# A change to a kernel

A Trainium2 kernel in Tile. Each change is traced through the code before it is run; then its result is given, and at the end why.

## The inputs

From the reference program:

~~~python
D_MODEL = 1024
BATCH = 1
SEQ = 512
DEPTH = 2
DEC_BATCH = 8
DEC_SEQ = 1
PAST_LEN = 2048
PAGE_SIZE = 128
N_A_LAYERS = DEPTH // 2
N_B_LAYERS = DEPTH - N_A_LAYERS
POOL_WINDOWS = (2, 4, 8, 16)
N_POOL_GROUPS = len(POOL_WINDOWS)
POOL_GROUP = D_MODEL // N_POOL_GROUPS
POOL_BUF = max(POOL_WINDOWS) - 1
N_HEADS = 16
N_KV = 4
HPG = N_HEADS // N_KV
HEAD_DIM = D_MODEL // N_HEADS
ROT_DIM = HEAD_DIM // 4
ROPE_THETA = 500000.0
L_CMP = 32
STRIDE = 16
CMP_PARTS = L_CMP // STRIDE
CMP_HIDDEN = 2 * HEAD_DIM
L_SEL = 64
SEL_RATIO = L_SEL // STRIDE
N_SEL = 16
WINDOW = 512
N_BRANCH = 3
D_FF = 4 * D_MODEL
NSA_QBLOCK = 32
RMS_EPS = 1e-6
NEG_INF = -1e30
FORCE_SCORE = 1e9
kernel_name = 'yoco_pool_nsa_step'
_drawn_inputs = setup_inputs
def setup_inputs(seed: int = 0) -> dict:
    key = jax.random.key(seed)
    ks = jax.random.split(key, 24)
    f32 = jnp.float32
    n_pages = PAST_LEN // PAGE_SIZE
    n_used = DEC_BATCH * n_pages
    n_pool = n_used + max(1, n_used // 4)
    win_buf = min(WINDOW, PAST_LEN)
    def nrm(k, shape, s=1.0):
        return jax.random.normal(k, shape, f32) * s
    page_table = jax.random.permutation(ks[6], n_pool)[:n_used].reshape(DEC_BATCH, n_pages).astype(jnp.int32)
    return {
        'x_prompt': nrm(ks[0], (BATCH, SEQ, D_MODEL)),
        'x_sample': nrm(ks[1], (DEC_BATCH, DEC_SEQ, D_MODEL)),
        'state_pool': nrm(ks[2], (N_A_LAYERS, DEC_BATCH, POOL_BUF, D_MODEL)),
        'cache_cmp_kv': nrm(ks[3], (n_pool, PAGE_SIZE, 2, N_KV, HEAD_DIM)),
        'cache_sel_kv': nrm(ks[4], (n_pool, PAGE_SIZE, 2, N_KV, HEAD_DIM)),
        'state_win_kv': nrm(ks[5], (DEC_BATCH, win_buf, 2, N_KV, HEAD_DIM)),
        'page_table': page_table,
        'norm_mix': 1.0 + nrm(ks[7], (DEPTH, D_MODEL), 0.05),
        'norm_ffn': 1.0 + nrm(ks[8], (DEPTH, D_MODEL), 0.05),
        'pool_w': nrm(ks[9], (N_A_LAYERS, N_POOL_GROUPS, POOL_GROUP, POOL_GROUP), POOL_GROUP ** -0.5),
        'pool_scale': 1.0 + nrm(ks[10], (N_A_LAYERS, D_MODEL), 0.1),
        'w_qg': nrm(ks[11], (N_B_LAYERS, D_MODEL, N_HEADS * HEAD_DIM + N_HEADS * N_BRANCH), D_MODEL ** -0.5),
        'w_o': nrm(ks[12], (N_B_LAYERS, N_HEADS * HEAD_DIM, D_MODEL), (N_HEADS * HEAD_DIM) ** -0.5),
        'norm_kv': 1.0 + nrm(ks[13], (D_MODEL,), 0.05),
        'w_kv': nrm(ks[14], (D_MODEL, N_BRANCH * 2 * N_KV * HEAD_DIM), D_MODEL ** -0.5),
        'cmp_pe': nrm(ks[15], (L_CMP, 2, HEAD_DIM), 0.1),
        'cmp_w1': nrm(ks[16], (2, L_CMP, HEAD_DIM, CMP_HIDDEN), (L_CMP * HEAD_DIM) ** -0.5),
        'cmp_w2': nrm(ks[17], (2, CMP_HIDDEN, HEAD_DIM), CMP_HIDDEN ** -0.5),
        'mlp_up': nrm(ks[18], (DEPTH, D_MODEL, D_FF), D_MODEL ** -0.5),
        'mlp_down': nrm(ks[19], (DEPTH, D_FF, D_MODEL), D_FF ** -0.5),
        'norm_final': 1.0 + nrm(ks[20], (D_MODEL,), 0.05),
    }
def setup_inputs(seed=0):
    import zlib
    import numpy as np
    out = dict(_drawn_inputs(seed))
    spreads = {}
    factors = {'cache_sel_kv': 3.282, 'cmp_pe': 3.359}
    for name, (base, spread) in spreads.items():
        noise = np.random.default_rng([zlib.crc32(name.encode()), seed]).standard_normal(out[name].shape)
        drawn = base * np.exp(spread * noise) if base else spread * noise
        out[name] = __import__('jax').numpy.asarray(drawn.astype(out[name].dtype))
    for name, factor in factors.items():
        out[name] = (out[name] * factor).astype(out[name].dtype)
    return out
~~~

## The kernel

This version passes the check below. Parts that the changes do not touch are left out, as marked.

~~~python
import concourse.bass as bass
import concourse.tile as tile
from concourse import mybir
from concourse.bass import ds
F32 = mybir.dt.float32
F32R = mybir.dt.float32r
BF16 = mybir.dt.bfloat16
I32 = mybir.dt.int32
AF = mybir.ActivationFunctionType
OP = mybir.AluOpType
AX = mybir.AxisListType
PSUM = bass.MemoryType.PSUM
# ... lines 13 to 17 left out
CT = 8
# ... lines 19 to 44 left out
    def __init__(self, eng, cost, run, after=(), bufs=(), due=1e9, lag=0.2, bias=0.0):
        self.bias = bias
        self.eng, self.cost, self.run, self.due, self.lag = eng, cost, run, due, lag
        self.after, self.bufs, self.end = [o for o in after if o], bufs, None
        for b in bufs:
            b.users.append(self)
def emit(ops, rings, taken=()):
# ... lines 52 to 64 left out
    def start(o):
# ... lines 66 to 71 left out
        for b in o.bufs:
            old = turns[b.kind]
            if b in old:
                continue
            x = len(old) + want.get(b.kind, 0) - rings[b.kind]
            want[b.kind] = want.get(b.kind, 0) + 1
            if x >= 0:
                for u in old[x].users:
# ... lines 80 to 110 left out
    after = None
# ... lines 112 to 114 left out
def trunk(tc, a, o):
# ... lines 116 to 501 left out
            V.scalar_tensor_tensor(d[:, :, 0:T], s[:, :, 16:], 1.0 / w, u[:, :, 16:16 + T], op0=OP.mult, op1=OP.subtract)
            r = pu.tile([P, 2, DB], F32, name="wr", bufs=1)
            V.tensor_reduce(r, us[:, c, :, 16 - w:], axis=AX.X, op=OP.add)
            V.scalar_tensor_tensor(d[:, :, T:], r, 1.0 / w, u[:, :, 16 + T:], op0=OP.mult, op1=OP.subtract)
        return ([lambda: rows(0), lambda: rows(1)] + [lambda lev=lev: level(lev) for lev in range(gi + 1)]
                + [means, lambda: (S.activation(xn[:, c, 0], box["d"], AF.Copy), lo_of(xn[:, c, 1], box["d"], xn[:, c, 0]))])
    def mm_tile():
        return st["mm"].tile([P, 2, 512], F32, name="mm", bufs=2)
    st["mm"] = pmm
    def gemm_job(w, xs, post, koff=0, m=128, load=True, kind="w"):
        box = {}
        def pe():
            box["ps"] = mm_tile()
            gemm(box["ps"], w, xs() if callable(xs) else xs, koff, m)
        extra = dict(loads=[(kind, w.load)], prep=w.split, free_prep={kind: 1}) if load else {}
        posts = post if isinstance(post, list) else [post]
        return Job(pe=pe, post=[f and (lambda f=f: f(box["ps"])) for f in posts], **extra)
    pool_w = [W(a["pw"][i]) for i in range(2)]
    def pool_post(ct):
        def post(ps):
            V.scalar_tensor_tensor(halves(h[:, ct]), view(ps), gv[:, 6, ct:ct + 1], halves(h[:, ct]), op0=OP.mult, op1=OP.add)
        return post
    def pool_unit(ct):
        gi = ct // 2
        xs = (lambda: [(xn[:, 2 * gi + k, 0], xn[:, 2 * gi + k, 1]) for k in range(2)])
        j = gemm_job(pool_w[ct // 4], xs, pool_post(ct), koff=2 * (ct % 4), load=(ct % 4 == 0))
        if ct % 2:
            j.post.append(lambda: [f for c in (ct - 1, ct) for f in (scaled(2, c), sq_acc(c))])
        return j
    def consts():
        V.tensor_copy(masks, cst[:, 256:640])
        V.tensor_copy(identb, ident)
    def squares(cts):
        for c in cts:
            t = pu.tile([P, 2, 16 + T], F32, name="ws", bufs=2) if c < 2 else pu.tile([P, 2, NT], F32, name="wd", bufs=2)
            S.activation(t[:, :, 0:NT], h[:, 2 * c:2 * c + 2], AF.Square)
            first_sq.append(t)
    jobs.append(pe_bias(0))
    jobs[-1].prep = lambda: split_w1(0)
    units = iter([pool_unit(ct) for ct in range(CT)])
    steps = iter([lambda: squares((0, 1)), lambda: squares((2, 3))] + [f for gi in range(4) for f in pool_steps(gi)])
    for c in LAYER:
        if c == "K":
            jobs += take(1)
        elif c == "n":
            jobs.append(first_norm())
        elif c == "u":
            jobs.append(next(units))
        else:
            p, f = jobs[-1].post, next(steps)
            if isinstance(p, list):
                p.append(f)
            else:
                jobs[-1].post = lambda p=p, f=f: (p and p(), f())
    def open_f():
        consts()
        close("pu")
        pool("pf")
    def mlp_jobs(l, filler, done, before=lambda: None):
        ap, kind = {}, "w2" if l else "w"
        def open_a():
            ap["p"] = pool("ap")
            if l:
                open_x()
        at = {}
        def up_post(f):
            def post(ps):
                r = tmp()
                V.scalar_tensor_tensor(halves(r), view(ps), 0.0, halves(rn), op0=OP.max, op1=OP.mult)
                t = ap["p"].tile([P, 2, NT], F32R, name="at", bufs=8)
                S.activation(t[:, 0], r, AF.Square)
                V.tensor_mul(r, r, r)
                lo_of(t[:, 1], r, t[:, 0])
                at[f] = t
            return post
        def down_post(q, ct):
            def post(ps):
                V.tensor_add(halves(h[:, ct]), halves(h[:, ct]), view(ps))
                if q == 3:
                    done(ct)
            return post
        js, units = [], []
        for q in range(4):
            if l and q:
                js += [j for i in range(4) for j in seven_jobs(q, i, at, ap)]
            for f in range(8 if not (l and q) else 0):
                js.append(gemm_job(W(a["up"][l, 8 * q + f]), xpairs, up_post(8 * q + f), kind=kind))
                if not l and q in (1, 2):
                    js[-1].after = lambda x=("wink", "winv")[q - 1], b=f: S.dma_start(o[x][b], a_in[x][b])
                if q == f == 0:
                    js[-1].post.insert(0, None)
                    js[-1].after = lambda: (before(), open_a())
                    units.append(js[-1])
                    js.append(norm_job())
                else:
                    units.append(js[-1])
                if l and 1 <= f <= 4:
                    units[-1].post[0] = lambda x=units[-1].post[0], ct=2 * f - 2: (x(), [normed(c) for c in (ct, ct + 1)])
                js += filler()
            for ct in range(CT):
                xs = (lambda q=q: [(at[8 * q + k][:, 0], at[8 * q + k][:, 1]) for k in range(8)])
                if l and q == 3:
                    continue
                js.append(gemm_job(W(a["down"][l, q, ct]), xs, down_post(q, ct), kind=kind))
                units.append(js[-1])
                if l and not q and ct < 7:
                    js[-1].post[0] = lambda x=js[-1].post[0], ct=ct: (x(), moving(ct))
                js += filler()
        if l:
            js.append(Job(hook=open_z))
            js += last_quarter(xs)
        else:
            steps = [sum_steps(n) for n in range(48)]
            for j, old, new in zip(units[4:], [()] + steps, [x[:1] for x in steps] + [()]):
                j.post.append(lambda fs=(*old[1:], *new[:1]): [f() for f in fs])
        js.append(Job(hook=lambda: close(*["wz"] * l, "ap")))
        return js
    def sum_steps(n):
        pair, j = divmod(n, 4)
        box = {}
        def load():
            box["w"] = pools["pf"][1].tile([P, 2, 2, 128], F32, name="sraw", bufs=1)
            src = a["up"][1, 8 + 2 * pair:10 + 2 * pair].rearrange("f p (h j) n -> p f h j n", h=2)[:, :, :, j]
            for f in range(2):
                G.dma_start(box["w"][:, f], src[:, f])
        def add():
            w, x = box["w"], pools["pf"][1].tile([P, 4, 128], F32, name="sout", bufs=1)
            box["x"] = x
            V.tensor_tensor(x[:, 0], w[:, 1, 0], w[:, 1, 1], op=OP.add)
            V.tensor_tensor(x[:, 1], w[:, 0, 0], w[:, 1, 0], op=OP.subtract)
            V.tensor_tensor(x[:, 2], x[:, 0], w[:, 0, 0], op=OP.subtract)
            V.tensor_tensor(x[:, 3], w[:, 0, 1], x[:, 2], op=OP.subtract)
        def store():
            G.dma_start(sums[pair].rearrange("p (s j) n -> p s j n", j=4)[:, :, j], box["x"])
        return load, add, store
    sv = {}
    def open_x():
        xs = pool("xs")
        sv["X"] = xs.tile([P, 7, 2, 4, NH], F32R, name="X")
        sv["xt"] = con.tile([P, CT, NT], F32, name="h")
        sv["n"] = 0
    def open_z():
        close("xs")
        pool("wz")
    def normed(ct):
        V.scalar_tensor_tensor(sv["xt"][:, ct], h[:, ct], gv[:, 3, ct:ct + 1], rn, op0=OP.mult, op1=OP.mult)
    def moving(i):
        x = sv["xt"].rearrange("p (k c) (h n) -> p k h c n", k=2, h=2)
        B = [[x[:, k, i] for i in range(2)] for k in range(2)]
        if i == 3:
            V.tensor_tensor(B[0][0], B[0][1], B[0][0], op=OP.subtract)
        elif i == 4:
            V.tensor_tensor(B[0][1], B[1][1], B[0][1], op=OP.subtract)
        elif i == 5:
            V.tensor_tensor(B[1][1], B[1][1], B[0][0], op=OP.subtract)
        elif i == 6:
            V.tensor_tensor(B[1][0], B[1][0], B[1][1], op=OP.subtract)
        src = (B[0][0], B[1][0], B[1][1], B[0][0], B[0][1], B[1][1], B[1][0])[i]
        S.activation(sv["X"][:, i, 0], src, AF.Copy)
        lo_of(sv["X"][:, i, 1], src, sv["X"][:, i, 0])
    def ring():
        n = sv["n"]
        sv["n"] += 1
        if n % 4 < 2:
            return [wp.tile([P, 8, 128], F32R, name=x, bufs=2) for x in ("whi", "wlo")]
        if n == 2:
            sv["dead"] = con.tile([P, 4, 2, NT], F32R, name="h").rearrange("p t z n -> p t (z n)")
        return [sv["dead"][:, 2 * (n % 4 - 2) + i, 0:1024].rearrange("p (k n) -> p k n", n=128) for i in range(2)]
    def seven_jobs(q, i, at, ap):
        f = 8 * q + 2 * i
        box = {}
        class D:
            def __init__(self, src, n=8):
                self.src, self.n = src, n
            def load(self):
                self.raw = wp.tile([P, 8, 128], F32, name="wraw", bufs=3)
                nc.sync.dma_start(self.raw[:, 0:self.n], self.src)
            def split(self):
                if self.n == 8:
                    self.hi, self.lo = ring()
                else:
                    self.hi, self.lo = (pools["xs"][1].tile([P, 4, 128], F32R, name=x) for x in ("dhi", "dlo"))
                S.activation(self.hi, self.raw[:, 0:self.n], AF.Copy)
                lo_of(self.lo, self.raw[:, 0:self.n], self.hi)
        s_ = sums[4 * (q - 1) + i].rearrange("p (g k) n -> p g k n", g=2)
        S13, A1, S24, A22 = D(s_[:, 0]), D(a["up"][1, f]), D(s_[:, 1]), D(a["up"][1, f + 1][:, 4:8], 4)
        def small(name):
            return pools["xs"][1].tile([P, NH], F32, name=name)
        def times(w, k0, x, out, first=True, last=True):
            for k in range(4):
                for wt, part in ((w.hi, 0), (w.hi, 1), (w.lo, 0)):
                    TE.matmul(out, wt[:, k0 + k], sv["X"][:, x, part, k], start=(first and k == 0 and wt is w.hi and part == 0),
                              stop=(last and k == 3 and wt is w.lo), skip_group_check=True)
        def pe5():
            t, u = mm_tile(), None
            box["c"], box["a"] = t[:, 0, 0:NH], t[:, 1, 0:NH]
            times(S13, 0, 3, box["c"])
# ... lines 699 to 749 left out
    def last_quarter(xs):
# ... lines 751 to 771 left out
        def norm(i):
# ... lines 773 to 788 left out
            steps = [lambda c=c: rows(c) for c in range(0, CT, 2)]
            return Job(pe=pe, post=[lambda: (post(), [f() for f in steps])] if i else [post] + steps)
# ... lines 791 to 955 left out
    for x, d in zip(k, KV_LATER):
# ... lines 957 to 978 left out
    def q_steps(t):
# ... lines 980 to 991 left out
        def new():
# ... lines 993 to 1001 left out
        return evac, turn, high, new, low
    def q_post(t):
        evac, turn, high, new, low = q_steps(t)
        return [lambda ps: (evac(ps), turn(V if Q_ROPE[t] else G)), lambda ps: (high(0), high(1), new()), lambda ps: (low(0), low(1))]
# ... lines 1006 to 1131 left out
    for x, d in zip(qs[:-1], Q_LATER):
# ... lines 1133 to 1461 left out
    def attend(wos):
        ops = []
        def op(eng, cost, run, after=(), bufs=(), **kw):
            ops.append(Op(eng, cost, run, after, bufs, **kw))
            return ops[-1]
        def last_queries():
            _, turn, high, new, low = last_q
            x = op("DVE", 4.0, lambda: None)
            x = op("DVE", 1.2, lambda: turn(V), [x], lag=0.3)
            ends = [op("POOL", 0.53, new, [x])]
# ... lines 1472 to 1478 left out
        taken, pbuf, before, turn = [], {}, None, {}
# ... lines 1480 to 1521 left out
        def pe_op(w, cost, run, after=(), bufs=(), **kw):
# ... lines 1523 to 1547 left out
        new = op("DVE", 0.26, post, [a], [tok])
        tok = Buf("sv")
        pe, copy, steps = sc_imp()
        a = pe_op(0.5, 0.43, pe, [cs], [tok])
        imp = a = op("DVE", 0.4, copy, [a], [tok])
        for f, cost in zip(steps, (0.9, 1.07, 1.07, 1.5, 1.07, 1.4)):
# ... lines 1554 to 1576 left out
        wsc = soft(2, [maxes[8], maxes[9], new])
        for c in range(8):
            keys(c)
        ssc = soft(1, [maxes[c] for c in range(8)] + [new])
# ... lines 1581 to 1755 left out
~~~

## The check

Each version is built for the chip and then run in the instruction-level simulator with its race detector on. The run must end, and the outputs must be finite and agree with the reference within bounds. A version can fail by a data race, a semaphore race, a deadlock, NaN or inf, wrong values, a read of memory that it has not written, or a refusal by the build. The simulator fills memory that was never written with NaN and refuses most reads of bytes that still belong to an earlier tile. Tile gives a tile its slot at its first write; tiles of one tag take their slots in the order in which the code first writes them, while other ready work may be reordered; a deadlock over slots is found when the kernel is built. The race detector takes semaphore waits and drains, with what follows from them, as order. Queue order serves between TensorE's matmuls and transposes, except in the row-tile case below; on another engine it does not order a compute instruction's write after an earlier compute instruction's read, whatever the distance. It also counts as data races, when nothing orders them, two engines on one PSUM bank and 32-partition quadrant, reads included; two matmuls from different row tiles of one tiling mode into one bank and quadrant; and two Pool instructions in which different Q7 cores both read or both write the same 16 partitions, the cores being counted from each operand's start partition. A wait on an engine's compute instruction covers its earlier compute instructions. Most reads of SBUF or PSUM bytes last written under another tensor's name are refused, padding included.

## Change 1, to the kernel above

~~~diff
--- before.py
+++ after.py
@@ -582,9 +582,9 @@
             return post
         js, units = [], []
         for q in range(4):
-            if l and q:
+            if l and q > 9:
                 js += [j for i in range(4) for j in seven_jobs(q, i, at, ap)]
-            for f in range(8 if not (l and q) else 0):
+            for f in range(8):
                 js.append(gemm_job(W(a["up"][l, 8 * q + f]), xpairs, up_post(8 * q + f), kind=kind))
                 if not l and q in (1, 2):
                     js[-1].after = lambda x=("wink", "winv")[q - 1], b=f: S.dma_start(o[x][b], a_in[x][b])
~~~

### Trace

1. The diff, in order.
   - `if l and q > 9:` makes the `seven_jobs` branch dead for q = 0..3. Gone are 3 × 4 calls, with their reads of `sums` and `sv["X"]`, their `D` weights, and the `ring()` calls that create `sv["dead"]`.
   - `for f in range(8):` now also runs for l = 1, q = 1, 2, 3. That adds 24 `gemm_job`s on `a["up"][1, 8q+f]`, kind "w2", PSUM tag "mm", tile tag "at", 24 more `filler()` calls, and the `normed` wrapping at f = 1..4.

2. Which blocks does l = 1 cover now? q = 0 gives at[0..7], q = 1 gives at[8..15], q = 2 gives at[16..23], q = 3 gives at[24..31]. The down jobs read `at[8 * q + k]` for k = 0..7, with q bound as a default. `xs` is set before the `continue`, so `last_quarter(xs)` holds q = 3 and reads at[24..31]. Every key is written by `up_post` before its reader.

3. Are the weights for q ≥ 1 stored plainly? `D(a["up"][1, f])` loads a whole [P, 8, 128] block with f = 8q + 2i, and `a["up"][1, f + 1][:, 4:8]` serves as A22. `sum_steps` forms A21+A22, A11-A21 and so on from the same array, into `sums`, never back into `a["up"]`. So blocks 8..31 are raw weights, just as q = 0 takes them. The direct product computes what the seven products combine to, and is not less accurate.

4. Is the moving operand still right for q = 1? `xpairs` serves l = 0 through all four quarters, and q = 0 of l = 1. `down_post` writes only `h` for q < 3; `moving` writes `xt` and `X`. No printed line between q = 0 and `last_quarter` of l = 1 writes `xn`. The definition of `xpairs` and parts of the allocation are left out. `up_post` multiplies by `rn`, which `normed` reads but does not change.

5. Does the repeated `normed` do harm? At q = 1, f = 1 it writes `sv["xt"][:, 0]` and `[:, 1]` from an `h` that down of q = 0 has altered. Readers of `xt` are the `moving(ct)` calls, wrapped only where `not q and ct < 7`, so the last is `moving(6)` in q = 0. Those come earlier in code, and Tile places waits for the ScalarE reads before the VectorE rewrite. Values for q ≥ 1 land where nothing printed reads them. `h` is only read there, so the residual stays.

6. Does the wrapping hit the right job? For q ≥ 1 the branch `else: units.append(js[-1])` precedes it, so `units[-1]` is the fresh up job, with post[0] its own function. The None insertion happens only at `q == f == 0`. Closed.

7. Slots of "at": bufs = 8. at[8] takes the slot of at[0] after the eight down jobs of q = 0, all written earlier in code; q = 3 likewise follows down of q = 2. No later tile is needed by an earlier reader, so no slot cycle arises. Layer 0 has the same sequence from the same lines.

8. What goes with the removed block? `sv["dead"]`, fourth tile of tag "h", was created in `ring()` at n == 2; `ring` has no other printed caller than `D.split`. `xt` then keeps its slot until q = 3, f = 4, before `last_quarter`. `X` is still allocated in `open_x` and written; `open_z` closes "xs" afterwards. The sums are still stored to DRAM and left unread, which is harmless. Space shrinks: small, dhi and dlo tiles no longer appear.

9. PSUM: each up job takes one [P, 2, 512] fp32 tile, 4 KiB, two banks, each matmul output inside one 2 KiB bank as the Trainium skill's PSUM page requires. It rotates over bufs = 2, with evacuation by `up_post` ordered by Tile. The operands are those q = 0 uses.

10. `filler()` for l = 1 is called 8·4 + 24 = 56 times instead of 32. Its body is left out, so an exhausted iterator cannot be excluded or shown. The inside of `last_quarter` is also partly left out; whether it names anything made by `seven_jobs` is not visible.

11. Weighing: no printed line yields a fault. The riskiest new access is the read of `xn` by `xpairs` in q = 1..3 of the second layer, supported by layer 0's identical use and by `down_post` touching only `h`. The rewriting of `xt` is closed by `if l and not q and ct < 7`. The forecast is that the plain products replace the seven-product form and the check passes.

Verdict before the run: it passes the check (chance of passing: 77 in 100).

### Result

The version passed the check.

## Why change 1 passed

A near version produced NaN or inf:

~~~text
NonfiniteError: sums0_69 has 131072 nan elements, 100%
~~~

From that version to this one:

~~~diff
--- before.py
+++ after.py
@@ -583,7 +583,7 @@
         js, units = [], []
         for q in range(4):
-            if l and q:
+            if l and q > 9:
                 js += [j for i in range(4) for j in seven_jobs(q, i, at, ap)]
-            for f in range(8 if not (l and q) else 0):
+            for f in range(8):
                 js.append(gemm_job(W(a["up"][l, 8 * q + f]), xpairs, up_post(8 * q + f), kind=kind))
                 if not l and q in (1, 2):
@@ -613,5 +613,5 @@
         else:
             steps = [sum_steps(n) for n in range(48)]
-            for j, old, new in zip([], [()] + steps, [x[:1] for x in steps] + [()]):
+            for j, old, new in zip(units[4:], [()] + steps, [x[:1] for x in steps] + [()]):
                 j.post.append(lambda fs=(*old[1:], *new[:1]): [f() for f in fs])
         js.append(Job(hook=lambda: close(*["wz"] * l, "ap")))
~~~

The change swaps the seven-product blocks of layer 1 for plain products. The easiest break is an up or down job that finds no operand, or one that still depends on the removed branch. `for f in range(8):` now makes at[8] to at[31], and each is written by `up_post` before `down_post` jobs or `last_quarter(xs)` read it. `sum_steps` only reads `a["up"]`, so blocks 8 to 31 remain raw weights.

The extra `normed` writes to `sv["xt"]` come after its last printed reader, kept to q = 0 by `if l and not q and ct < 7`.

In the near version `zip([], ...)` attached no `sum_steps`, while `if l and q:` still ran `seven_jobs`, whose `D(s_[:, 0])` loads `sums`. Nothing had written that DRAM, which the simulator fills with NaN. The 131072 elements are 128 × 8 × 128, exactly one `s_[:, g]` half, so the message likely names such a load.

Here both ends are closed: `zip(units[4:], ...)` stores the sums (60 jobs for 49 entries), and `if l and q > 9:` removes their only printed reader. The second hunk alone gives back the kernel above, which passes the check; the first hunk alone should clear this message too, but no run of it is shown. The deciding rule, that unwritten memory is NaN, comes from the check as stated.

On a chip. No chip run of this version is shown, and a pass in the simulator leaves that open.

The trace in hindsight. Steps 2, 3 and 7 decided it: every `at` key has a writer, the weights are raw, and the slots turn over as in layer 0. Step 8 noted the sums "left unread", the side of the near failure that this change touches. The counts hold: 3 × 4 calls removed, 24 jobs added, 56 fillers against 32, 4 KiB per "mm" tile. Step 8's "fourth tile of tag "h"" and step 3's equivalence to the seven products rest on left-out lines, as does step 4's view of `xpairs`. The pass settles, for the simulator, the doubts of step 10 on `filler()` and `last_quarter`.

To carry over. When a precomputed operand's consumer is replaced by the direct computation, check that the raw data is still intact and that every new key is written before it is read. When only the producer goes, look for a reader left behind.
